# Hybrid layer: state-space chunks, forgetting attention, output projection and gated FFN

A Trainium2 kernel in Tile, and a series of changes to it. Each change is traced through the code, then its result is given.

The kernel walks four parts of 512 prompt tokens; the tile of sample tokens, `SMP`, joins part 0. In each part `a_head` normalises the inputs and `a_body` projects them, storing q, k, z and x blocks in DRAM tiles, with float32 values split into high and low halves for three matmuls. `attention` is a Python generator that interleaves `t_phase` of one head pair, `s_phase` of the next pair and a side queue of `ssd_chunk` generators, all sharing tagged slots of pool `b` and four `s` banks of PSUM. `sample_attention` handles the sample tokens after part 0's attention, and both branches write `mix_d`. `out_proj` reads `mix_d`, and the FFN follows in pools opened later; tracked reads and writes of tiles, together with slot releases, order the engines and DMA queues.

## The inputs

The reference program's inputs, by name, type and shape:

~~~text
x_prompt: float32 [1, 2048, 1024]
x_sample: float32 [8, 16, 1024]
cache_fox_k: float32 [1, 8, 512, 8, 64]
cache_fox_v: float32 [1, 8, 512, 8, 64]
cache_fox_logf: float32 [1, 8, 512, 8]
state_ssd: float32 [1, 8, 8, 64, 128]
state_ssd_conv: float32 [1, 8, 3, 1024]
state_ffn_conv: float32 [1, 8, 2, 5632]
norm1_g: float32 [1, 1024]
w_in: float32 [1, 1024, 3088]
ssd_conv_w: float32 [1, 4, 1024]
ssd_conv_b: float32 [1, 1024]
ssd_dt_bias: float32 [1, 8]
ssd_a_log: float32 [1, 8]
ssd_d: float32 [1, 8]
ssd_norm_g: float32 [1, 512]
fox_f_bias: float32 [1, 8]
w_out: float32 [1, 1024, 1024]
norm2_g: float32 [1, 1024]
w_up: float32 [1, 1024, 5632]
ffn_conv_w: float32 [1, 3, 5632]
ffn_conv_b: float32 [1, 5632]
w_down: float32 [1, 2816, 1024]
final_norm_g: float32 [1024]
~~~

## The kernel

This version passes the check below. Parts that the changes do not touch are left out, as marked.

~~~python
from contextlib import ExitStack
import concourse.bass as bass
import concourse.tile as tile
from concourse import mybir
from concourse.masks import make_identity
from concourse._compat import with_exitstack
F32 = mybir.dt.float32
F32R = mybir.dt.float32r
BF16 = mybir.dt.bfloat16
AF = mybir.ActivationFunctionType
ALU = mybir.AluOpType
AX = mybir.AxisListType
PSUM = bass.MemoryType.PSUM
DRAM = bass.MemoryType.DRAM
P = 128
D = 1024
KT = D // P
SEQ = 2048
NB = 8
NT = 16
PAST = 512
TOK = SEQ + NB * NT
NTILE = TOK // P
SMP = NTILE - 1
H = 8
HD = 64
FF = 2816
NFF = FF // P
EPS = 1e-6
NEG = -1.0e30
C_Z, C_X, C_DT, C_Q, C_K, C_V, C_F = 0, 512, 1536, 1544, 2056, 2568, 3080
PAD1 = 4
PAD2 = 2
NPART = 4
FPARTS = [
    [(0, 384, False), (384, 768, False)],
    [(768, 1152, False), (1152, 1536, False)],
    [(1536, 1920, False), (1920, 2048, True)],
]
GRP = 2
KB = 5
DQ = "sasa"
YB = 9
XB = 1
QB = 4
PB = 4
def win_width(w, pad, spad):
    return pad + (w[1] - w[0]) + ((spad + NT) * NB if w[2] else 0)
def win_tiles(w):
    return [c for c in range(w[0] // P, w[1] // P)] + ([SMP] if w[2] else [])
@with_exitstack
def hybrid_step(ctx: ExitStack, tc: tile.TileContext, i: dict, o: dict):
    nc = tc.nc
    V, S, G, T = nc.vector, nc.scalar, nc.gpsimd, nc.tensor
    dma, dW, dS, dA = ({"s": nc.sync, "a": nc.scalar, "g": nc.gpsimd}[x].dma_start for x in DQ)
    ctx.enter_context(nc.allow_non_contiguous_dma(reason="small layout moves"))
    dram = ctx.enter_context(tc.tile_pool(name="dram", bufs=1, space=DRAM))
    q1_d = dram.tile([H, 2, HD, SEQ], F32, name="q1_d")
    q2_d = dram.tile([H, 68, SEQ], F32, name="q2_d")
    k1_d = dram.tile([H, 2, HD, SEQ], F32, name="k1_d")
    k2_d = dram.tile([H, 68, SEQ], F32, name="k2_d")
    qs_d = dram.tile([4, P, P], F32, name="qs_d")
    z_d = dram.tile([NTILE, P, 512], F32, name="z_d")
    xb_d = dram.tile([NTILE, P, 8, P], F32, name="xb_d")
    mix_d = dram.tile([NTILE, P, KT, P], F32, name="mix_d")
    h_d = dram.tile([NTILE, P, D], F32, name="h_d")
    ac_d = dram.tile([NTILE, H, P], F32, name="ac_d")
    st_d = dram.tile([H, 4, 3, 512], F32, name="st_d")
    sf_d = dram.tile([2, NB, H, PAST], F32, name="sf_d")
    kT_d = o["p_fox_kT"]
    const = ctx.enter_context(tc.tile_pool(name="const", bufs=1))
    ident = const.tile([P, P], F32, name="ident")
    make_identity(nc, ident)
    mhalf = const.tile([P, 4], F32, name="mhalf")
    V.memset(mhalf, -0.5)
    B = ExitStack()
    cb = B.enter_context(tc.tile_pool(name="cb", bufs=1, side="right"))
    ones = cb.tile([P, P], F32, name="ones")
    V.memset(ones, 1.0)
    tri = cb.tile([P, P], F32, name="tri")
    G.affine_select(tri, ones, pattern=[[1, P]], compare_op=ALU.is_ge, fill=0.0, base=0, channel_multiplier=-1)
    blkb = cb.tile([P, NB], F32, name="blkb")
    V.tensor_reduce(blkb, ident.rearrange("p (t b) -> p b t", b=NB), op=ALU.add, axis=AX.X)
    blk2 = cb.tile([P, NT, NB], F32, name="blk2")
    V.tensor_copy(blk2, blkb[:, None, :].to_broadcast([P, NT, NB]))
    blk2 = blk2.rearrange("p t b -> p (t b)")
    btri = cb.tile([P, P], F32, name="btri")
    G.affine_select(btri, blk2, pattern=[[1, P]], compare_op=ALU.is_ge, fill=0.0, base=0, channel_multiplier=-1)
    o3 = ones.rearrange("p (b t) -> p b t", t=NT)
    bh3 = cb.tile([P, 8, NT], F32, name="bh3")
    G.affine_select(bh3, o3, pattern=[[-NT, 8], [0, NT]], compare_op=ALU.is_ge, fill=0.0, base=0, channel_multiplier=1)
    G.affine_select(bh3, bh3, pattern=[[NT, 8], [0, NT]], compare_op=ALU.is_ge, fill=0.0, base=NT - 1, channel_multiplier=-1)
    identb = cb.tile([P, P], BF16, name="identb")
    V.tensor_copy(identb, ident)
    maskT = cb.tile([P, P], BF16, name="maskT")
    V.memset(maskT, 0.0)
    G.affine_select(maskT, maskT, pattern=[[-1, P]], compare_op=ALU.is_ge, fill=NEG, base=0, channel_multiplier=1)
    cw1 = cb.tile([P, 8, 5], F32, name="cw1")
    dma(cw1, i["cw1"])
    V.tensor_scalar_mul(cw1, cw1, 0.5)
    g1c = cb.tile([P, KT], F32, name="g1c")
    dma(g1c, i["g1c"])
    b16 = cb.tile([P, 16], F32, name="b16")
    dma(b16[:, 0:8], i["ssd_dt_bias"][0:1, :].to_broadcast([P, 8]))
    dma(b16[:, 8:16], i["fox_f_bias"][0:1, :].to_broadcast([P, 8]))
    abc = cb.tile([P, 8], F32, name="abc")
    dma(abc, i["ssd_a_log"][0:1, :].to_broadcast([P, 8]))
    S.activation(abc, abc, AF.Exp)
    V.tensor_scalar_mul(abc, abc, -1.0)
    dbc = cb.tile([P, 8], F32, name="dbc")
    dma(dbc, i["ssd_d"][0:1, :].to_broadcast([P, 8]))
    ngB = cb.tile([P, 512], F32, name="ngB")
    dma(ngB, i["ssd_norm_g"][0:1, :].to_broadcast([P, 512]))
    cs1 = cb.tile([P, 8, 27], F32, name="cs1")
    dt_t = cb.tile([P, NTILE, 8], F32, name="dt_t")
    acs = cb.tile([P, NTILE, 8], F32, name="acs")
    te = cb.tile([P, NTILE, 8], F32, name="te")
    ea = cb.tile([P, NTILE, 8], F32, name="ea")
    dec = cb.tile([P, 16, 8], F32, name="dec")
    decs = cb.tile([P, NB, 8], F32, name="decs")
    car = cb.tile([P, 8], F32, name="car")
    V.memset(car, 0.0)
    nfs = cb.tile([8, 2, P], F32, name="nfs")
    sst = cb.tile([P, 512], F32, name="sst")
    V.memset(sst, 0.0)
    def split(src, hi, lo, heng, leng):
        if heng is S:
            S.copy(hi, src)
        else:
            heng.tensor_copy(hi, src)
        leng.tensor_sub(lo, src, hi.bitcast(F32))
    def rsq(ss, n):
        G.tensor_scalar(ss, ss, 1.0 / n, EPS, op0=ALU.mult, op1=ALU.add)
        G.tensor_tensor(ss, ss, mhalf[:, 0:ss.shape[1]], op=ALU.pow)
    def mm3(ps, whi, wlo, wt, W, n):
        for k in range(n):
            T.matmul(ps[:, :W], whi(k), wt[:, 0, k, :W], start=k == 0, stop=False)
            T.matmul(ps[:, :W], whi(k), wt[:, 1, k, :W], start=False, stop=False)
            T.matmul(ps[:, :W], wlo(k), wt[:, 0, k, :W], start=False, stop=k == n - 1)
    def h3(ap):
        return ap.rearrange("p (h d) -> p h d", h=8)
    def b8(ap):
        return ap.unsqueeze(2).to_broadcast([P, 8, 64])
    A = ExitStack()
    bp = B.enter_context(tc.tile_pool(name="b", bufs=1, side="right"))
    psb = B.enter_context(tc.tile_pool(name="psb", bufs=1, space=PSUM, side="right"))
    ap_ = A.enter_context(tc.tile_pool(name="a", bufs=1, reuse_waits="tile"))
    psa = A.enter_context(tc.tile_pool(name="psa", bufs=1, space=PSUM, reuse_waits="tile"))
    def at(shape, tag, bufs, dt=F32):
        return ap_.tile(shape, dt, tag=tag, name=tag, bufs=bufs)
    def mmt():
        return psa.tile([P, 512], F32, tag="mm", name="mm", bufs=2)
    def tpt():
        return psa.tile([P, 512], F32, tag="tp", name="tp", bufs=1)
    def bt_(shape, tag, bufs, dt=F32):
        return bp.tile(shape, dt, tag=tag, name=tag, bufs=bufs)
    def pss():
        return psb.tile([P, 512], F32, tag="s", name="s", bufs=4)
    sc1 = cb.tile([P, 8, 3, NB], F32, name="sc1")
# ... lines 160 to 177 left out
    def part_windows(p):
        t0 = p * 512
        return [(t0, t0 + 256, False), (t0 + 256, t0 + 512, p == 0)]
    def a_head(p, prev):
        res = []
        first = p == 0
        for e, w in enumerate(part_windows(p)):
            W = win_width(w, PAD1, 3)
            wt = at([P, 2, KT, W], f"nT{e}", 1, F32R)
            if prev is None:
                V.memset(wt[:, :, :, 0:PAD1].bitcast(F32), 0.0)
            else:
                pw, pt = prev
                ed = PAD1 + pw[1] - pw[0]
                V.tensor_copy(wt[:, :, :, 0:PAD1], pt[:, :, :, ed - PAD1:ed].bitcast(F32))
            groups = [(w[0] // P, 2, PAD1, i["xTw"][w[0] // 256])]
            if w[2]:
                sb = PAD1 + w[1] - w[0]
                V.memset(wt[:, :, :, sb:sb + 3 * NB].bitcast(F32), 0.0)
                groups.append((SMP, 1, sb + 3 * NB, i["xTs"]))
            for c0, n, col, xsrc in groups:
                N = n * P
                pr = tpt()
                if first:
                    xa = at([P, 2, KT, P], "cmw", 2).rearrange("p c k d -> p c (k d)")
                    dA(xa[:, 0:n], i["xr"][c0:c0 + n].rearrange("c p d -> p c d"))
                xTs = []
                for kk in range(0, KT, 4):
                    xT = at([P, 4, 256], "qk" if first else "xT", 2 if first else 1)
                    if first:
                        dma(xT[:, :, :N], xsrc[:, kk:kk + 4])
                    xTs.append(xT)
                for c in range(n):
                    ss = at([P, 2], "ss", 2)
                    if first:
                        S.activation(xa[:, c], xa[:, c], AF.Square, accum_out=ss[:, 0:1])
                    else:
                        for hf in range(2):
                            xt = at([P, 512], "xt", XB)
                            dA(xt, i["xr"][c0 + c][:, hf * 512:(hf + 1) * 512])
                            S.activation(xt, xt, AF.Square, accum_out=ss[:, hf:hf + 1])
                        V.tensor_add(ss[:, 0:1], ss[:, 0:1], ss[:, 1:2])
                    ss = ss[:, 0:1]
                    rsq(ss, D)
                    dg = at([P, P], "dg", 1)
                    V.tensor_scalar_mul(dg, ident, ss)
                    T.matmul(pr[:, c * P:(c + 1) * P], ones, dg, start=True, stop=True)
                for kk in range(0, KT, 4):
                    xT = xTs[kk // 4]
                    if not first:
                        dma(xT[:, :, :N], xsrc[:, kk:kk + 4])
                    for k in range(4):
                        V.scalar_tensor_tensor(xT[:, k, :N], xT[:, k, :N], g1c[:, kk + k:kk + k + 1], pr[:, :N],
                                               op0=ALU.mult, op1=ALU.mult)
                    split(xT[:, :, :N], wt[:, 0, kk:kk + 4, col:col + N], wt[:, 1, kk:kk + 4, col:col + N], S,
                          V if first and kk else G)
            prev = (w, wt)
            res.append(prev)
        wins_of[p] = res
        return prev
# ... lines 238 to 347 left out
    def a_body(p):
# ... lines 349 to 365 left out
        def use_v(half):
            def f(ps, c):
                vt = at([P, 256], "ev", 3)
                S.copy(vt, ps[:, 0:256])
                dS(o["v"][c][:, half * 256:(half + 1) * 256], vt)
                if half == 1:
                    V.tensor_copy(dtf[:, 4 if c == SMP else c % 4], ps[:, 256:272])
            return f
        def use_z(half):
            def f(ps, c):
                th = at([P, 256], "ev", 3)
                S.activation(th, ps[:, 0:256], AF.Tanh, scale=0.5)
                zt = at([P, 256], "ev", 3)
                V.scalar_tensor_tensor(zt, th, 1.0, ps[:, 0:256], op0=ALU.add, op1=ALU.mult)
                dS(z_d[c][:, half * 256:(half + 1) * 256], zt)
            return f
# ... lines 382 to 384 left out
        def load_cm(ct):
            raw = at([P, 4 * 272], "craw", 2)
            dW(raw[:, 0:D], i["w_cm"][ct])
            wc = at([P, 2, KT, P], "cmw", 2, F32R)
            split(raw[:, 0:D].rearrange("p (k c) -> p k c", c=P), wc[:, 0], wc[:, 1], S, G)
            return wc
        def proj_cm(ct, use):
            wc = load_cm(ct)
            for w, wt in wins:
                W = win_width(w, PAD1, 3)
                ps = mmt()
                mm3(ps, lambda k: wc[:, 0, k, :], lambda k: wc[:, 1, k, :], wt, W, KT)
                use(ps, w, W)
        def use_qk(kind, pair):
            sc = 0.125 if kind == 0 else 1.0
            sp = at([P, 2, 512], "qk", 2, F32R)
            def f(ps, w, W):
                n = w[1] - w[0]
                src = ps[:, PAD1:PAD1 + n]
                cc = slice(w[0] % 512, w[0] % 512 + n)
                S.activation(sp[:, 0, cc], src, AF.Copy, scale=sc)
                V.scalar_tensor_tensor(sp[:, 1, cc], src, sc, sp[:, 0, cc].bitcast(F32), op0=ALU.mult, op1=ALU.subtract)
                if kind:
                    kf = at([P, 256], "ev", 3)
                    S.copy(kf, src)
                    dS(kT_d[pair, :, w[0]:w[1]], kf)
                if w[2]:
                    st = at([P, 256], "ev", 3)
                    S.activation(st[:, 0:P], ps[:, W - P:W], AF.Copy, scale=sc)
                    dS((o["s_fox_kT"] if kind else qs_d)[pair], st[:, 0:P])
                if w[1] % 512:
                    return
                tt = slice(w[1] - 512, w[1])
                for e in range(2):
                    h = 2 * pair + e
                    hi, lo = (sp[e * 64:(e + 1) * 64, a].bitcast(F32) for a in range(2))
                    dS((k1_d if kind else q1_d)[h, 0, :, tt], hi)
                    dS((k1_d if kind else q1_d)[h, 1, :, tt], hi if kind else lo)
                    dS((k2_d if kind else q2_d)[h, 0:64, tt], lo if kind else hi)
            return f
        def use_x(ct):
            def f(ps, w, W):
                n = w[1] - w[0]
                ac = at([P, 384], "cac", 2)
                th = at([P, 384], "cth", 2)
                regs = [(1, 1, 0, n)]
                if w[2]:
                    regs.append((PAD1 + n, NB, n, P))
                off = n + (P if w[2] else 0)
                for a, st, of, cnt in regs:
                    av = ac[:, of:of + cnt]
                    S.activation(av, ps[:, a + 3 * st:a + 3 * st + cnt], AF.Identity, scale=cw1[:, ct, 3:4], bias=cw1[:, ct, 4:5])
                    for j in range(3):
                        V.scalar_tensor_tensor(av, ps[:, a + j * st:a + j * st + cnt], cw1[:, ct, j:j + 1], av,
                                               op0=ALU.mult, op1=ALU.add)
                    if of:
                        V.tensor_add(ac[:, of:of + 24], ac[:, of:of + 24], sc1[:, ct].rearrange("p t b -> p (t b)"))
                S.activation(th[:, :off], ac[:, :off], AF.Tanh)
                V.scalar_tensor_tensor(th[:, :off], th[:, :off], 1.0, ac[:, :off], op0=ALU.add, op1=ALU.mult)
                c0 = w[0] // P
                dS(xb_d[c0:c0 + 2, :, ct, :].rearrange("c p t -> p c t"), th[:, 0:256].rearrange("p (c t) -> p c t", t=P))
                if w[2]:
                    dS(xb_d[SMP, :, ct, :], th[:, 256:384])
                    V.tensor_copy(cs1[:, ct, 3:27], ps[:, W - 24:W])
                if w[1] == SEQ:
                    V.tensor_copy(cs1[:, ct, 0:3], ps[:, W - 3:W])
            return f
        for pair in range(4):
            proj_cm(pair, use_qk(0, pair))
            proj_cm(4 + pair, use_qk(1, pair))
        yield
        for ct in range(8):
            proj_cm(8 + ct, use_x(ct))
# ... lines 458 to 462 left out
    def ssd_chunk(c):
# ... lines 464 to 476 left out
        for g in range(2):
            T.matmul(pb[:, 256 + g * P:256 + (g + 1) * P], xb[:, 4 + g], xb[:, 6 + g], start=True, stop=True)
        yield
        bs = bt_([P, 512], "bs", 1)
        bt, sc = bs[:, 0:256], bs[:, 256:512].rearrange("p (g l) -> p g l", g=2)
        S.copy(bt, pb[:, 0:256])
        V.tensor_mul(sc, pb[:, 256:512].rearrange("p (g l) -> p g l", g=2),
                     (btri if smp else tri)[:, None, :].to_broadcast([P, 2, P]))
        yield
        sg4 = sg.rearrange("p (g h) l -> p g h l", g=2)
        V.tensor_mul(sg4, sg4, sc.unsqueeze(2).to_broadcast([P, 2, 4, P]))
        yield
        px = pss()
        for k in range(4):
# ... lines 491 to 496 left out
        G.tensor_mul(h3(xe), h3(xd), b8(te[:, c]))
        yield
        py = pss()
        for h in range(8):
            for hf in range(2):
                T.matmul(py[hf * 64:(hf + 1) * 64, h * 64:(h + 1) * 64], sg[:, h, hf * 64:(hf + 1) * 64],
                         xd[:, h * 64:(h + 1) * 64], start=True, stop=True)
        yield
        V.tensor_add(yt, yt, py)
        po = pss()
        if not smp:
            for g in range(2):
                T.matmul(po[:, g * 256:(g + 1) * 256], xb[:, 6 + g], sst[:, g * 256:(g + 1) * 256], start=True, stop=True)
            pn = pss()
            for g in range(2):
                T.matmul(pn[:, g * 256:(g + 1) * 256], bt[:, g * P:(g + 1) * P], xe[:, g * 256:(g + 1) * 256], start=True, stop=True)
            V.tensor_mul(h3(sst), h3(sst), b8(dec[:, c]))
            V.tensor_add(sst, sst, pn)
        else:
            for b in range(NB):
                yield
                s0 = bt_([P, 512], "yl", 2)
                dma(s0, i["s0T"][b])
                cm = bt_([P, 2, P], "cm", 1)
                V.memset(cm, 0.0)
                V.tensor_copy(cm.rearrange("p g (t b) -> p g t b", b=NB)[:, :, :, b],
                              xb[:, 6:8].rearrange("p g (t b) -> p g t b", b=NB)[:, :, :, b])
                for g in range(2):
                    T.matmul(po[:, g * 256:(g + 1) * 256], cm[:, g], s0[:, g * 256:(g + 1) * 256],
                             start=b == 0 and g == 0, stop=b == NB - 1 and g == 1, skip_group_check=True)
                xeb = bt_([P, 512], "pr", PB)
                V.tensor_scalar_mul(xeb, xe, blkb[:, b:b + 1])
                pn = pss()
                for g in range(2):
                    T.matmul(pn[:, g * 256:(g + 1) * 256], bt[:, g * P:(g + 1) * P], xeb[:, g * 256:(g + 1) * 256],
                             start=True, stop=True)
                V.tensor_mul(h3(s0), h3(s0), b8(decs[:, b]))
                V.tensor_add(s0, s0, pn)
                dS(o["s_ssdT"][b], s0)
        yield
        V.tensor_mul(h3(xd), h3(po), b8(ea[:, c]))
        V.tensor_add(yt, yt, xd)
        V.scalar_tensor_tensor(yt, yt, 0.5, zt, op0=ALU.mult, op1=ALU.mult)
        yield
        ss = bt_([P, 2], "ss", 2)
        for g in range(2):
            S.activation(xd[:, g * 256:(g + 1) * 256], yt[:, g * 256:(g + 1) * 256], AF.Square, accum_out=ss[:, g:g + 1])
        rsq(ss, 256)
        for g in range(2):
            gs = slice(g * 256, (g + 1) * 256)
            V.scalar_tensor_tensor(yt[:, gs], yt[:, gs], ss[:, g:g + 1], ngB[:, gs], op0=ALU.mult, op1=ALU.mult)
        yield
        pt = pss()
        for k in range(4):
            T.transpose(pt[:, k * P:(k + 1) * P], yt[:, k * P:(k + 1) * P], ident)
        S.copy(zt, pt)
        dS(mix_d[c, :, 0:4, :], zt.rearrange("p (k t) -> p k t", t=P))
        if c == SMP - 1:
            dS(o["p_ssdT"], sst)
    def load_k(h, kb):
        k12 = bt_([P, 2, 528], "k12", KB, F32R)
        cc = slice(kb * 512, (kb + 1) * 512)
        dma(k12[:, 0, 0:512].bitcast(F32), k1_d[h].rearrange("a d k -> (a d) k")[:, cc])
        dma(k12[0:68, 1, 0:512].bitcast(F32), k2_d[h, :, cc])
        return k12
    def load_v(pair, kb):
        vr = bt_([P, 4, P], "v", 2)
        dma(vr, o["v"][4 * kb:4 * kb + 4, :, pair * P:(pair + 1) * P].rearrange("c p d -> p c d"))
        return vr
    def load_q(h, qb):
        q12 = bt_([P, 2, 512], "q12", QB, F32R)
        cc = slice(qb * 512, (qb + 1) * 512)
        dma(q12[:, 0].bitcast(F32), q1_d[h].rearrange("a d k -> (a d) k")[:, cc])
        dma(q12[0:68, 1].bitcast(F32), q2_d[h, :, cc])
        return q12
    def s_phase(h, qb, done):
        q12 = load_q(h, qb)
        nm = bt_([P, 4, 4], "nm", 2)
        dn = bt_([P, 4, 4], "dn", 2)
        for kb in range(qb + 1):
            k12 = load_k(h, kb)
            for qi in range(4):
                W = (qi + 1) * P if kb == qb else 512
                ps = pss()
                qs = slice(qi * P, (qi + 1) * P)
                T.matmul(ps[:, :W], q12[:, 0, qs], k12[:, 0, :W], start=True, stop=False)
                T.matmul(ps[:, :W], q12[0:68, 1, qs], k12[0:68, 1, :W], start=False, stop=kb != qb)
                if kb == qb:
                    T.matmul(ps[:, W - P:W], identb, maskT, start=False, stop=True)
                V.tensor_reduce(nm[:, qi, kb:kb + 1], ps[:, :W], op=ALU.max, axis=AX.X, negate=True)
                S.activation(ps[:, :W], ps[:, :W], AF.Exp, bias=nm[:, qi, kb:kb + 1], accum_out=dn[:, qi, kb:kb + 1])
                yield
        nb = qb + 1
        rd = bt_([P, 3, 4], "rd", 2)
        M = bt_([P, 4], "M", 2)
        if nb > 1:
            V.tensor_reduce(M, nm[:, :, :nb], op=ALU.min, axis=AX.X)
            V.tensor_sub(nm[:, :, :nb], nm[:, :, :nb], M.unsqueeze(2).to_broadcast([P, 4, nb]))
            S.activation(nm[:, :, :nb], nm[:, :, :nb], AF.Exp, scale=-1.0)
            V.tensor_mul(dn[:, :, :nb], dn[:, :, :nb], nm[:, :, :nb])
            V.tensor_reduce(rd[:, 2], dn[:, :, :nb], op=ALU.add, axis=AX.X)
        else:
            V.tensor_copy(M, nm[:, :, 0])
            V.tensor_copy(rd[:, 2], dn[:, :, 0])
        V.reciprocal(rd[:, 2], rd[:, 2])
        mh = bt_([P, 2, 4], "mh", 2, F32R)
        split(M, mh[:, 0], mh[:, 1], V, V)
        V.tensor_copy(rd[:, 0:2], mh.bitcast(F32))
        pt = pss()
        T.transpose(pt[0:12, 0:128], rd.rearrange("p a c -> p (a c)"), ident)
        rr = bt_([12, P], "rr", 2)
        V.tensor_copy(rr, pt[0:12, 0:128])
        dS(st_d[h, qb].rearrange("a (c p) -> (a c) p", p=P), rr)
        dma(q12[66:68, 1].bitcast(F32), st_d[h, qb, 0:2])
        if h % 2 == 0:
            rdb_of[0] = bt_([P, 512], "rdb", 2)
        rdb = rdb_of[0]
        dma(rdb[(h % 2) * 64:(h % 2 + 1) * 64], st_d[h, qb, 2:3].to_broadcast([64, 512]))
        done.append((q12, rdb))
    rdb_of = [None]
    def t_phase(pair, qb, qq, rdb):
        pv = psb.tile([P, 512], F32, tag="pv", name="pv", bufs=1)
        order = [qb] + list(range(qb))
        late = None
        def weigh(vr, jj, of, prs, first, last):
            for e in range(2):
                T.matmul(pv[e * 64:(e + 1) * 64, of:512], vr[:, jj, e * 64:(e + 1) * 64], prs[e][:, :512 - of],
                         start=first, stop=last)
        for kb in order:
            kk = [load_k(2 * pair + e, kb) for e in range(2)]
            vr = load_v(pair, kb)
            for jj in range(4):
                of = jj * P if kb == qb else 0
                W = 512 - of
                js = slice(jj * P, (jj + 1) * P)
                prs = []
                for e in range(2):
                    ps = pss()
                    T.matmul(ps[:, :W], kk[e][:, 0, js], qq[e][:, 0, of:], start=True, stop=False)
                    T.matmul(ps[:, :W], kk[e][0:68, 1, js], qq[e][0:68, 1, of:], start=False, stop=kb != qb)
                    if kb == qb:
                        T.matmul(ps[:, 0:P], maskT, identb, start=False, stop=True)
                    pr = bt_([P, 528], "pr", PB)
                    S.activation(pr[:, :W], ps[:, :W], AF.Exp)
                    prs.append(pr)
                if late:
                    weigh(*late)
                late = (vr, jj, of, prs, kb == qb and jj == 0, kb == order[-1] and jj == 3)
                yield
        weigh(*late)
        yl = bt_([P, 512], "yl", 2)
        V.tensor_mul(yl, pv, rdb)
        dS(mix_d[4 * qb:4 * qb + 4, :, 4 + pair, :].rearrange("c p t -> p c t"), yl.rearrange("p (c t) -> p c t", t=P))
    def attention(p, others):
        def scores(pair, done):
            for e in range(2):
                yield from s_phase(2 * pair + e, p, done)
        cur = []
        for _ in scores(0, cur):
            pass
        for pair in range(4):
            if pair % 2 == 0:
                side = (None for g, _ in others[pair // 2] for _ in g)
                total = sum(n for _, n in others[pair // 2])
                units = 2 * 4 * (p + 1)
                k, given = 0, 0
            nxt = []
            ahead = scores(pair + 1, nxt) if pair < 3 else iter(())
            for _ in t_phase(pair, p, [c[0] for c in cur], cur[0][1]):
                next(ahead, None)
                next(ahead, None)
                k += 1
                while given < total * k // units:
                    next(side, None)
                    given += 1
            for _ in ahead:
                pass
            cur = nxt
            if pair % 2:
                for _ in side:
                    pass
                yield
    def sample_attention():
        ex = bt_([P, 8, NT], "yt", 1)
        keep = bt_([P, NT], "keep", 1)
        G.affine_select(ex, bh3, pattern=[[-NT, 8], [-1, NT]], compare_op=ALU.is_ge, fill=0.0, base=0, channel_multiplier=1)
        V.tensor_reduce(keep, ex.rearrange("p h t -> p t h"), op=ALU.add, axis=AX.X)
        sm = bt_([P, NT], "sm", 1)
# ... lines 685 to 694 left out
        HW = (PAST + NT) // 2
        par = bt_([P, 2], "par", 1)
        for e in range(2):
            V.tensor_reduce(par[:, e:e + 1], bh3[:, :, 0].rearrange("p (j e) -> p e j", e=2)[:, e], op=ALU.add, axis=AX.X)
        qTs = bt_([P, 4, P], "xd", 1)
        dma(qTs, qs_d.rearrange("j p t -> p j t"))
        kTs = bt_([P, 4, P], "yt", 1)
        dma(kTs, o["s_fox_kT"].rearrange("j p t -> p j t"))
        qbd = bt_([P, NB, 4, 2 * NT], "q12", QB)
        V.memset(qbd, 0.0)
        for e in range(2):
            rs = slice(e * 64, (e + 1) * 64)
            for j in range(4):
                V.tensor_copy(qbd[rs, :, j, e * NT:(e + 1) * NT], qTs[rs, j].rearrange("p (t b) -> p b t", b=NB))
        for b in range(NB):
            for a in range(2):
                dma(nfb[32 * a:32 * a + 8, 0:PAST].bitcast(F32), sf_d[a, b])
                V.tensor_copy(nfb[32 * a:32 * a + 8, PAST:], nfs[:, a].rearrange("p (t b) -> p b t", b=NB)[:, b])
            kT, vc = [], []
            for a in range(2):
                kt = bt_([P, 2, PAST + NT], "k12", KB)
                dma(kt[:, :, 0:PAST], i["ckT"][b, 2 * a:2 * a + 2].rearrange("j p k -> p j k"))
                V.tensor_copy(kt[:, :, PAST:], kTs.rearrange("p j (t b) -> p j b t", b=NB)[:, 2 * a:2 * a + 2, b])
                kT += [kt[:, 0], kt[:, 1]]
            vn = bt_([NT, 512], "yl", 2)
            dma(vn, o["v"][SMP].rearrange("(t b) d -> b t d", b=NB)[b])
            for a in range(2):
                vt = bt_([P, 2, 528], "k12", KB)
                dma(vt[:, :, 0:512], i["cv"][b, a * 256:(a + 1) * 256].rearrange("(c p) d -> p c d", p=P))
                vc += [vt[:, 0], vt[:, 1]]
            ps = [pss(), pss()]
            for e in range(2):
                cc = slice(e * HW, (e + 1) * HW)
                for j in range(4):
                    T.matmul(ps[e][32 * j:32 * j + 32, :HW], qbd[:, b, j], kT[j][:, cc], start=True, stop=False,
                             tile_position=(0, 32 * j))
                T.matmul(ps[e][:, :HW], eh, nfb[:, cc], start=False, stop=True)
            V.tensor_add(ps[1][:, HW - NT:HW], ps[1][:, HW - NT:HW], sm)
            nm = bt_([P, 8], "snm", 2)
            for e in range(2):
                V.tensor_reduce(nm[:, e:e + 1], ps[e][:, :HW], op=ALU.max, axis=AX.X, negate=True)
            V.tensor_tensor(nm[:, 2:3], nm[:, 0:1], nm[:, 1:2], op=ALU.min)
            pr = bt_([P, PAST + NT], "pr", PB)
            for e in range(2):
                S.activation(pr[:, e * HW:(e + 1) * HW], ps[e][:, :HW], AF.Exp, bias=nm[:, 2:3], accum_out=nm[:, 3 + e:4 + e])
# ... lines 740 to 745 left out
            pT = bt_([P, 512], "pr", PB)
            S.copy(pT, pk)
            pk = pss()
            T.transpose(pk[0:NT, 0:P], pr[:, PAST:], ident)
            pt5 = bt_([NT, P], "bs", 1)
            V.tensor_copy(pt5, pk[0:NT, 0:P])
            pz = pss()
            for c in range(5):
                for j in range(4):
                    js = slice(j * P, (j + 1) * P)
                    T.matmul(pz[32 * j:32 * j + 32, 0:P], pT[:, c * P + 32 * j:c * P + 32 * j + 32] if c < 4 else pt5[:, 32 * j:32 * j + 32],
                             vc[c][:, js] if c < 4 else vn[:, js], start=c == 0, stop=c == 4, tile_position=(0, 32 * j))
            zs = bt_([P, 64], "zs", 2)
            V.tensor_scalar_mul(zs, pz[:, 0:64], nm[:, 6:7])
            V.scalar_tensor_tensor(zs, pz[:, 64:128], nm[:, 7:8], zs, op0=ALU.mult, op1=ALU.add)
            pk = pss()
            T.transpose(pk[0:64, 0:P], zs, ident)
            V.tensor_copy(ys.rearrange("p h (t b) -> p h t b", b=NB)[:, :, :, b], pk[0:64, 0:P].rearrange("p (h t) -> p h t", t=NT))
        for h in range(H):
            dS(mix_d[SMP, (h % 2) * 64:(h % 2 + 1) * 64, 4 + h // 2, :], ys[:, h])
    def out_weights():
        wo = []
        for k in range(KT):
            raw = op.tile([P, D], F32, tag="raw", name="raw", bufs=2)
            dW(raw, i["w_out"][0, k * P:(k + 1) * P, :])
            w = op.tile([P, 2, D], F32R, tag="wo", name="wo", bufs=KT)
            split(raw, w[:, 0], w[:, 1], S, G)
            wo.append(w)
        return wo
    def out_proj(c):
        mr = op.tile([P, KT, P], F32, tag="raw", name="raw", bufs=2)
        dA(mr, mix_d[c])
        mx = op.tile([P, 2, KT, P], F32R, tag="mx", name="mx", bufs=2)
        split(mr, mx[:, 0], mx[:, 1], S, V)
        y = op.tile([P, D], F32, tag="y", name="y", bufs=1)
        dA(y, i["xr"][c])
        for e in range(2):
            cc = slice(e * 512, (e + 1) * 512)
            ps = pso.tile([P, 512], F32, tag="dn", name="dn")
            for k in range(KT):
                T.matmul(ps, mx[:, 0, k], wo[k][:, 0, cc], start=k == 0, stop=False)
                T.matmul(ps, mx[:, 0, k], wo[k][:, 1, cc], start=False, stop=False)
                T.matmul(ps, mx[:, 1, k], wo[k][:, 0, cc], start=False, stop=k == KT - 1)
            V.tensor_add(y[:, cc], y[:, cc], ps)
        dS(h_d[c], y)
    def rms2(xt, gB, dst):
        ss = tp.tile([P, 1], F32, tag="ss", name="ss")
        S.activation(dst, xt, AF.Square, accum_out=ss)
        rsq(ss, D)
        V.scalar_tensor_tensor(dst, xt, ss, gB, op0=ALU.mult, op1=ALU.mult)
    ys_ = {}
    nwin = []
    def prep(w):
        W = win_width(w, PAD2, 2)
        wt = nTp.tile([P, 2, KT, W], F32R, tag="nT", name="nT")
# ... lines 801 to 809 left out
        for c in win_tiles(w):
            col = PAD2 + c * P - w[0] if c != SMP else sb + 2 * NB
            y = yp.tile([P, D], F32, tag="y", name="y")
            dA(y, h_d[c])
            ys_[c] = y
            nt = tp.tile([P, D], F32, tag="nt", name="nt")
            rms2(y, g2B, nt)
            for kk in range(2):
                ptt = pst.tile([P, 4, P], F32, tag="tp", name="tp")
# ... lines 819 to 822 left out
    def load_w(src):
        raw = rp.tile([P, D], F32, tag="raw", name="raw")
        dW(raw, src)
        wr = bp3.tile([P, 2, D], F32R, tag="w", name="wr")
        split(raw, wr[:, 0], wr[:, 1], S, G)
        return wr
    def up(f, wg, ht, base, w, wt):
        W = win_width(w, PAD2, 2)
# ... lines 831 to 833 left out
        for e in range(2):
            ct = f + e * NFF
            ps = psm.tile([P, 512], F32, tag="mm", name="mm")
# ... lines 837 to 841 left out
            ac = tp.tile([P, 512], F32, tag=f"ac{e}", name="ac")
# ... lines 843 to 858 left out
    def down(g, tiles):
        for n, c in enumerate(tiles):
            for e in range(2):
                cc = slice(e * 512, (e + 1) * 512)
                ps = psd.tile([P, 512], F32, tag="dn", name="dn")
                ts_ = slice(n * P, (n + 1) * P)
                for x, (ht, wd) in enumerate(g):
                    T.matmul(ps, ht[:, 0, ts_], wd[:, 0, cc], start=x == 0, stop=False)
                    T.matmul(ps, ht[:, 0, ts_], wd[:, 1, cc], start=False, stop=False)
                    T.matmul(ps, ht[:, 1, ts_], wd[:, 0, cc], start=False, stop=x == len(g) - 1)
                V.tensor_add(ys_[c][:, cc], ys_[c][:, cc], ps)
    def finish(c):
        nt = tp.tile([P, D], F32, tag="nt", name="nt")
        rms2(ys_.pop(c), gfB, nt)
        dS(o["y"][c], nt)
    def ffn_part(x):
# ... lines 875 to 878 left out
        for f0 in range(0, NFF, GRP):
            fs = range(f0, f0 + GRP)
            hts, wgs = {}, {}
            def begin(f):
                hts[f] = bp3.tile([P, 2, len(tiles) * P], F32R, tag="w", name="wr")
                wgs[f] = [load_w(i["w_up"][f + e * NFF]) for e in range(2)]
            def one_up(f, k):
                up(f, wgs[f], hts[f], k * len(win_tiles(part[0])) * P, *wins[k])
            if f0 == 0 or f0 + GRP >= NFF:
                for f in fs:
                    begin(f)
                    one_up(f, 0)
                if f0 == 0 and x > 0:
                    prep(part[1])
                    wins.append(nwin[-1])
# ... lines 894 to 900 left out
            g = [(hts[f], load_w(i["w_down"][0, f * P:(f + 1) * P, :])) for f in fs]
            if f0 + GRP >= NFF and not last:
                prep(FPARTS[x + 1][0])
            down(g, tiles)
        if last:
            dS(o["conv2"], cs2)
        for c in tiles:
            finish(c)
    def chunks(*cs):
        return [(ssd_chunk(c), 18 if c == SMP else 10) for c in cs]
    prev = None
    for p in range(NPART):
        prev = a_head(p, prev)
        body = a_body(p)
        next(body)
        others = [[chunks(), chunks()], [chunks(SMP, 0), chunks(1, 2, 3)], [chunks(4, 5), chunks(6, 7)],
                  [chunks(8, 9, 10, 11), chunks(12, 13, 14, 15)]][p]
        att = attention(p, others)
        next(att)
        if p < NPART - 1:
            next(att)
        if p == 0:
            sample_attention()
        next(body)
    next(att)
    A.close()
    O = ExitStack()
    op = O.enter_context(tc.tile_pool(name="op", bufs=1, reuse_waits="tile"))
    pso = O.enter_context(tc.tile_pool(name="pso", bufs=3, space=PSUM, reuse_waits="tile"))
    wo = out_weights()
    for c in [SMP] + list(range(12)):
        out_proj(c)
    B.close()
    F = ExitStack()
    one = F.enter_context(tc.tile_pool(name="o3", bufs=1, side="right", reuse_waits="tile"))
    nTp = F.enter_context(tc.tile_pool(name="nT2", bufs=2, side="right", reuse_waits="tile"))
    yp = F.enter_context(tc.tile_pool(name="y3", bufs=YB, side="right", reuse_waits="tile"))
    tp = F.enter_context(tc.tile_pool(name="t3", bufs=2, side="right", reuse_waits="tile"))
    psm = F.enter_context(tc.tile_pool(name="psm3", bufs=3, space=PSUM, side="right", reuse_waits="tile"))
    pst = F.enter_context(tc.tile_pool(name="pst3", bufs=2, space=PSUM, side="right", reuse_waits="tile"))
    g2B = one.tile([P, D], F32, name="g2B")
    dA(g2B, i["norm2_g"][0:1, :].to_broadcast([P, D]))
    for w in FPARTS[0]:
        prep(w)
    for c in range(12, 16):
        out_proj(c)
    gfB = one.tile([P, D], F32, name="gfB")
    dA(gfB, i["final_norm_g"].rearrange("(a d) -> a d", a=1).to_broadcast([P, D]))
    cw2 = one.tile([P, 2 * NFF, 4], F32, name="cw2")
    dA(cw2, i["cw2"])
    s2 = tp.tile([P, 2 * NFF, 2, NB], F32, tag="nt", name="s2")
    dA(s2, i["st2"])
    sc2 = one.tile([P, 2 * NFF, 2, NB], F32, name="sc2")
    tm2 = tp.tile([P, 2 * NFF, NB], F32, tag="ac0", name="tm2")
# ... lines 955 to 959 left out
    cs2 = one.tile([P, 2 * NFF, 18], F32, name="cs2")
    O.close()
    rp = F.enter_context(tc.tile_pool(name="r3", bufs=3, reuse_waits="tile"))
    bp3 = F.enter_context(tc.tile_pool(name="b3", bufs=9, reuse_waits="tile"))
    psd = F.enter_context(tc.tile_pool(name="psd3", bufs=3, space=PSUM, reuse_waits="tile"))
# ... lines 965 to 970 left out
    def tiles_cm(w):
        n = w.shape[1] // P
        return w.reshape(KT, P, n, P).transpose(2, 1, 0, 3)
    def tiles_tm(w):
        return w.reshape(KT, P, w.shape[1]).transpose(1, 0, 2)
# ... lines 976 to 999 left out
_OUTS = [("y", (NTILE, P, D)), ("v", (NTILE, P, 512)), ("p_fox_kT", (4, P, SEQ)), ("s_fox_kT", (4, P, P)),
# ... lines 1001 to 1003 left out
    def sample(a):
        return a.reshape(NT, NB, *a.shape[1:]).swapaxes(0, 1)
# ... lines 1006 to 1020 left out
def kernel(**inputs):
# ... lines 1022 to 1027 left out
    for name, a in _lay_in(inputs).items():
        arrays[f"in_{name}"] = a
        ins[name] = nc.dram_tensor(f"in_{name}", a.shape, _mybir.dt.from_np(a.dtype), kind="ExternalInput").ap()
    for name, shape in _OUTS:
        outs[name] = nc.dram_tensor(f"out_{name}", shape, _mybir.dt.float32, kind="ExternalOutput").ap()
# ... lines 1033 to 1037 left out
~~~

## The check

Each version is built for the chip and then run in the instruction-level simulator with its race detector on. The run must end, and the outputs must be finite and agree with the reference within bounds. A version can fail by a data race (a PSUM bank conflict among them), a semaphore race, a deadlock, NaN or inf, wrong values, a read of memory that it has not written, or a refusal by the build. The simulator fills memory that was never written with NaN and refuses most reads of bytes that still belong to an earlier tile. Tile gives a tile its slot at its first write; tiles of one tag take their slots in the order in which the code first writes them, while other ready work may be reordered; a deadlock over slots is found when the kernel is built.

## Change 1, to the kernel above

~~~diff
--- before.py
+++ after.py
@@ -651,15 +651,15 @@
         def scores(pair, done):
             for e in range(2):
                 yield from s_phase(2 * pair + e, p, done)
+        rest = [x for g in others for x in [g]]
+        total = sum(n for _, n in rest)
+        side = (None for g, _ in rest for _ in g)
+        units = 4 * 4 * (p + 1)
+        k, given = 0, 0
         cur = []
         for _ in scores(0, cur):
             pass
         for pair in range(4):
-            if pair % 2 == 0:
-                side = (None for g, _ in others[pair // 2] for _ in g)
-                total = sum(n for _, n in others[pair // 2])
-                units = 2 * 4 * (p + 1)
-                k, given = 0, 0
             nxt = []
             ahead = scores(pair + 1, nxt) if pair < 3 else iter(())
             for _ in t_phase(pair, p, [c[0] for c in cur], cur[0][1]):
@@ -672,10 +672,8 @@
             for _ in ahead:
                 pass
             cur = nxt
-            if pair % 2:
-                for _ in side:
-                    pass
-                yield
+        for _ in side:
+            pass
     def sample_attention():
         ex = bt_([P, 8, NT], "yt", 1)
         keep = bt_([P, NT], "keep", 1)
@@ -730,6 +728,7 @@
                              tile_position=(0, 32 * j))
                 T.matmul(ps[e][:, :HW], eh, nfb[:, cc], start=False, stop=True)
             V.tensor_add(ps[1][:, HW - NT:HW], ps[1][:, HW - NT:HW], sm)
+            yield
             nm = bt_([P, 8], "snm", 2)
             for e in range(2):
                 V.tensor_reduce(nm[:, e:e + 1], ps[e][:, :HW], op=ALU.max, axis=AX.X, negate=True)
@@ -749,12 +748,14 @@
             T.transpose(pk[0:NT, 0:P], pr[:, PAST:], ident)
             pt5 = bt_([NT, P], "bs", 1)
             V.tensor_copy(pt5, pk[0:NT, 0:P])
+            yield
             pz = pss()
             for c in range(5):
                 for j in range(4):
                     js = slice(j * P, (j + 1) * P)
                     T.matmul(pz[32 * j:32 * j + 32, 0:P], pT[:, c * P + 32 * j:c * P + 32 * j + 32] if c < 4 else pt5[:, 32 * j:32 * j + 32],
                              vc[c][:, js] if c < 4 else vn[:, js], start=c == 0, stop=c == 4, tile_position=(0, 32 * j))
+            yield
             zs = bt_([P, 64], "zs", 2)
             V.tensor_scalar_mul(zs, pz[:, 0:64], nm[:, 6:7])
             V.scalar_tensor_tensor(zs, pz[:, 64:128], nm[:, 7:8], zs, op0=ALU.mult, op1=ALU.add)
@@ -906,27 +907,22 @@
             dS(o["conv2"], cs2)
         for c in tiles:
             finish(c)
-    def chunks(*cs):
-        return [(ssd_chunk(c), 18 if c == SMP else 10) for c in cs]
+    def chunks(p):
+        return [(ssd_chunk(c), 10) for c in range(4 * p, 4 * p + 4)]
     prev = None
     for p in range(NPART):
         prev = a_head(p, prev)
         body = a_body(p)
         next(body)
-        others = [[chunks(), chunks()], [chunks(SMP, 0), chunks(1, 2, 3)], [chunks(4, 5), chunks(6, 7)],
-                  [chunks(8, 9, 10, 11), chunks(12, 13, 14, 15)]][p]
-        att = attention(p, others)
-        next(att)
-        if p < NPART - 1:
-            next(att)
-        if p == 0:
-            sample_attention()
+        attention(p, ([(ssd_chunk(SMP), 18), (sample_attention(), 24)] if p == 1 else []) + (chunks(p - 1) if p else []))
         next(body)
-    next(att)
     A.close()
     O = ExitStack()
     op = O.enter_context(tc.tile_pool(name="op", bufs=1, reuse_waits="tile"))
     pso = O.enter_context(tc.tile_pool(name="pso", bufs=3, space=PSUM, reuse_waits="tile"))
+    for g, _ in chunks(NPART - 1):
+        for _ in g:
+            pass
     wo = out_weights()
     for c in [SMP] + list(range(12)):
         out_proj(c)
~~~

The change makes `attention` a plain function with one side queue, turns `sample_attention` into a generator queued in part 1, and runs the last four `ssd_chunk` calls after `A.close()`. Two things are to be checked: whether the `k12` tiles that `sample_attention` holds across its yields leave slots for `load_k`, and whether `qbd` and the q tiles of two pairs can share the `QB` slots of `q12`.

In part 1 `total` is 18 + 24 + 40 = 82 and `units` is 32, so after the seventh `t_phase` step the side queue has been given 82·7 // 32 = 17 resumes in all. `ssd_chunk(SMP)` prints sixteen yields, so the seventeenth resume enters `sample_attention`. The five `k12` slots then go two to `t_phase` (`kb` 0), one to `s_phase` of head 3 (`kb` 1) and two to the `kt` tiles. No slot is left for `vt`.

`QB = 4`: heads 0 and 1 feed the running `t_phase`, and fourteen resumes of `ahead`, at eight yields per head, have reached head 3. All four `q12` slots are held when `V.memset(qbd, 0.0)` needs one.

Heads 0 and 1 are still read by step eight, `jj` = 3. Its `ps = pss()` comes after `ps = [pss(), pss()]` in tag `s`, and those two tiles are first written by matmuls reading `qbd[:, b, j]`. Heads 2 and 3 wait for pair 1, later still. The matmuls that would free attention's three `k12` tiles stand behind the same `s` tiles. The circle is closed at the memset.

Verdict: it deadlocks.

Result: the version deadlocked.

~~~text
DeadlockException: Deadlock detected!
Tile q12_4452 (needed by I-4453, InstMemset from kernel.py::702) is waiting for a slot of tag 'q12' (without tag= or offset=, a tile's tag is its name) of pool 'b' (bufs=4); all of that tag's slots are held by q12_3865, q12_3940, q12_4035, q12_4286.
Tile v_4992 (needed by I-4993, InstDMACopy from kernel.py::564) is waiting for a slot of tag 'v' (without tag= or offset=, a tile's tag is its name) of pool 'b' (bufs=2); all of that tag's slots are held by v_4252, v_4623.
Tile k12_4474 (needed by I-4475, InstDMACopy from kernel.py::721) is waiting for a slot of tag 'k12' (without tag= or offset=, a tile's tag is its name) of pool 'b' (bufs=5); all of that tag's slots are held by k12_4246, k12_4249, k12_4401, k12_4466, k12_4469.
[cut]
~~~

## Change 2, to the kernel above

~~~diff
--- before.py
+++ after.py
@@ -651,15 +651,15 @@
         def scores(pair, done):
             for e in range(2):
                 yield from s_phase(2 * pair + e, p, done)
+        rest = [x for g in others for x in [g]]
+        total = sum(n for _, n in rest)
+        side = (None for g, _ in rest for _ in g)
+        units = 4 * 4 * (p + 1)
+        k, given = 0, 0
         cur = []
         for _ in scores(0, cur):
             pass
         for pair in range(4):
-            if pair % 2 == 0:
-                side = (None for g, _ in others[pair // 2] for _ in g)
-                total = sum(n for _, n in others[pair // 2])
-                units = 2 * 4 * (p + 1)
-                k, given = 0, 0
             nxt = []
             ahead = scores(pair + 1, nxt) if pair < 3 else iter(())
             for _ in t_phase(pair, p, [c[0] for c in cur], cur[0][1]):
@@ -672,10 +672,8 @@
             for _ in ahead:
                 pass
             cur = nxt
-            if pair % 2:
-                for _ in side:
-                    pass
-                yield
+        for _ in side:
+            pass
     def sample_attention():
         ex = bt_([P, 8, NT], "yt", 1)
         keep = bt_([P, NT], "keep", 1)
@@ -906,27 +904,24 @@
             dS(o["conv2"], cs2)
         for c in tiles:
             finish(c)
-    def chunks(*cs):
-        return [(ssd_chunk(c), 18 if c == SMP else 10) for c in cs]
+    def chunks(p):
+        return [(ssd_chunk(c), 10) for c in range(4 * p, 4 * p + 4)]
     prev = None
     for p in range(NPART):
         prev = a_head(p, prev)
         body = a_body(p)
         next(body)
-        others = [[chunks(), chunks()], [chunks(SMP, 0), chunks(1, 2, 3)], [chunks(4, 5), chunks(6, 7)],
-                  [chunks(8, 9, 10, 11), chunks(12, 13, 14, 15)]][p]
-        att = attention(p, others)
-        next(att)
-        if p < NPART - 1:
-            next(att)
+        attention(p, ([(ssd_chunk(SMP), 18)] if p == 1 else []) + (chunks(p - 1) if p else []))
         if p == 0:
             sample_attention()
         next(body)
-    next(att)
     A.close()
     O = ExitStack()
     op = O.enter_context(tc.tile_pool(name="op", bufs=1, reuse_waits="tile"))
     pso = O.enter_context(tc.tile_pool(name="pso", bufs=3, space=PSUM, reuse_waits="tile"))
+    for g, _ in chunks(NPART - 1):
+        for _ in g:
+            pass
     wo = out_weights()
     for c in [SMP] + list(range(12)):
         out_proj(c)
~~~

The change makes `attention` a plain function with one side queue for all four pairs, feeds it the previous part's chunks, and runs the last four after `A.close()`. Two things are to be checked: whether each `ssd_chunk` still follows the writes of `xb_d` and `z_d` and the `sst` update it needs, and whether the last chunks write `mix_d` before `out_proj` reads it.

`use_x` stores `xb_d` after the printed `yield` of `a_body`, and `use_z` of the same `a_body` stores `z_d`. Part p queues `chunks(p - 1)`, so both `next(body)` steps for those tiles precede `attention(p, ...)`. The sample columns belong to part 0, and `ssd_chunk(SMP)` is queued in part 1. `side` finishes one generator before starting the next, and `for _ in side:` empties it before `attention` returns. Hence `sst` sees chunks 0–3, 4–7 and 8–11 in order; the sample chunk works on `s0` and leaves `sst` alone.

Chunks 12–15 run in `for g, _ in chunks(NPART - 1):`, after the last `next(body)`. `A.close()` ends only pools `a` and `psa`; the printed chunk lines allocate through `bt_` and `pss`, whose pools stay open until `B.close()`. Four `s` banks, one `pv` and three of `pso` make eight. The stores `dS(mix_d[c, :, 0:4, :], ...)` stand before `wo = out_weights()`, and `dA(mr, mix_d[c])` reads the same DRAM tile, so the tracked dependency makes it wait for them.

Verdict: it passes the check.

Result: the version passed the check.

## Change 3, on top of change 2

~~~diff
--- before.py
+++ after.py
@@ -747,12 +747,14 @@
             T.transpose(pk[0:NT, 0:P], pr[:, PAST:], ident)
             pt5 = bt_([NT, P], "bs", 1)
             V.tensor_copy(pt5, pk[0:NT, 0:P])
+            yield
             pz = pss()
             for c in range(5):
                 for j in range(4):
                     js = slice(j * P, (j + 1) * P)
                     T.matmul(pz[32 * j:32 * j + 32, 0:P], pT[:, c * P + 32 * j:c * P + 32 * j + 32] if c < 4 else pt5[:, 32 * j:32 * j + 32],
                              vc[c][:, js] if c < 4 else vn[:, js], start=c == 0, stop=c == 4, tile_position=(0, 32 * j))
+            yield
             zs = bt_([P, 64], "zs", 2)
             V.tensor_scalar_mul(zs, pz[:, 0:64], nm[:, 6:7])
             V.scalar_tensor_tensor(zs, pz[:, 64:128], nm[:, 7:8], zs, op0=ALU.mult, op1=ALU.add)
@@ -911,9 +913,7 @@
         prev = a_head(p, prev)
         body = a_body(p)
         next(body)
-        attention(p, ([(ssd_chunk(SMP), 18)] if p == 1 else []) + (chunks(p - 1) if p else []))
-        if p == 0:
-            sample_attention()
+        attention(p, ([(ssd_chunk(SMP), 18), (sample_attention(), 24)] if p == 1 else []) + (chunks(p - 1) if p else []))
         next(body)
     A.close()
     O = ExitStack()
~~~

The change adds two yields to `sample_attention` and moves it from a direct call in part 0 to the side queue of part 1's `attention`, after `ssd_chunk(SMP)`. Two things are to be checked: whether `qbd` can hold a `q12` slot while `s_phase` and `t_phase` take theirs, and whether the `k12` and `pr` tiles live at the yields leave slots for the interleaved attention work.

`QB = 4`, and in part 1 `t_phase` of pair 0 reads the `q12` tiles of heads 0 and 1 while `ahead` loads those of heads 2 and 3. `total` is 82 and `units` is 32, so step seven brings the side queue to 82·7 // 32 = 17 resumes. After the sixteen printed yields of `ssd_chunk(SMP)`, the seventeenth enters `sample_attention`; head 3, eight yields after head 2, is already loaded. `V.memset(qbd, 0.0)` needs a fifth `q12` slot.

Heads 0 and 1 are freed by step eight, `jj` = 3. Its `ps = pss()` follows `ps = [pss(), pss()]` in tag `s`, and those tiles are first written by matmuls reading `qbd[:, b, j]`. Heads 2 and 3 are freed by pair 1, later. So `qbd` waits for itself.

The instructions on either side of the new yields never become ready. `k12` is full with two tiles of `t_phase`, one of `s_phase` and two `kt`, and the remaining readers of the first three stand behind the same `s` tiles. The sample's `pr` is an exponential of those unwritten `ps` tiles. Nothing outside the circle frees a slot.

Verdict: it deadlocks.

Result: the version deadlocked.

~~~text
DeadlockException: Deadlock detected!
Tile q12_4452 (needed by I-4453, InstMemset from kernel.py::702) is waiting for a slot of tag 'q12' (without tag= or offset=, a tile's tag is its name) of pool 'b' (bufs=4); all of that tag's slots are held by q12_3865, q12_3940, q12_4035, q12_4286.
Tile v_5167 (needed by I-5168, InstDMACopy from kernel.py::564) is waiting for a slot of tag 'v' (without tag= or offset=, a tile's tag is its name) of pool 'b' (bufs=2); all of that tag's slots are held by v_4252, v_4665.
Tile k12_4474 (needed by I-4475, InstDMACopy from kernel.py::721) is waiting for a slot of tag 'k12' (without tag= or offset=, a tile's tag is its name) of pool 'b' (bufs=5); all of that tag's slots are held by k12_4246, k12_4249, k12_4401, k12_4466, k12_4469.
[cut]
~~~

## Change 4, to the kernel above

~~~diff
--- before.py
+++ after.py
@@ -39,7 +39,6 @@
 ]
 GRP = 2
 KB = 5
-DQ = "sasa"
 YB = 9
 XB = 1
 QB = 4
@@ -52,7 +51,8 @@
 def hybrid_step(ctx: ExitStack, tc: tile.TileContext, i: dict, o: dict):
     nc = tc.nc
     V, S, G, T = nc.vector, nc.scalar, nc.gpsimd, nc.tensor
-    dma, dW, dS, dA = ({"s": nc.sync, "a": nc.scalar, "g": nc.gpsimd}[x].dma_start for x in DQ)
+    dma = dW = dS = nc.sync.dma_start
+    dA = nc.scalar.dma_start
     ctx.enter_context(nc.allow_non_contiguous_dma(reason="small layout moves"))
     dram = ctx.enter_context(tc.tile_pool(name="dram", bufs=1, space=DRAM))
     q1_d = dram.tile([H, 2, HD, SEQ], F32, name="q1_d")
~~~

The change drops the `DQ` string and binds the DMA helpers directly, which moves the `dW` weight loads from the scalar queue to the sync queue. Two things are to be checked: whether weight loads that wait for `craw` or `raw` slots can share the sync queue with `dma` and `dS` without a circular wait, and whether every use of `DQ` and the four helpers still resolves.

`load_cm` fills `craw`, two slots, through `dW`. A load waits for the `raw` two before it, which `split` reads with `S.copy` and `G.tensor_sub`. Those wait for a `cmw` slot, freed by an earlier `mm3`; that waits for an `mm` bank, freed by the reads in `use`, whose `ev` tiles are freed by earlier `dS` stores. Every link stands before the waiting load in the code. The Trainium skill's page "DMA: Bandwidth & Descriptors" puts a semaphore wait on the issuing sequencer, so a waiting load can delay later sync transfers, but none of those is in its chain. In `out_weights` two `raw` slots are emptied by `split` into `wo`, which has `KT` = 8 slots for eight tiles; `load_w` has three, emptied the same way.

`DQ` is printed at its definition and in `for x in DQ`, and both lines go. `dma = dW = dS = nc.sync.dma_start` and `dA = nc.scalar.dma_start` bind all four names in the same scope before their first use. The old string gave s, a, s, a, so only `dW` moves, and data dependencies are kept by completion semaphores rather than by queue choice.

Verdict: it passes the check.

Result: the version passed the check.

## Change 5, to the kernel above

~~~diff
--- before.py
+++ after.py
@@ -501,7 +501,6 @@
             for hf in range(2):
                 T.matmul(py[hf * 64:(hf + 1) * 64, h * 64:(h + 1) * 64], sg[:, h, hf * 64:(hf + 1) * 64],
                          xd[:, h * 64:(h + 1) * 64], start=True, stop=True)
-        yield
         V.tensor_add(yt, yt, py)
         po = pss()
         if not smp:
@@ -514,7 +513,6 @@
             V.tensor_add(sst, sst, pn)
         else:
             for b in range(NB):
-                yield
                 s0 = bt_([P, 512], "yl", 2)
                 dma(s0, i["s0T"][b])
                 cm = bt_([P, 2, P], "cm", 1)
@@ -533,7 +531,6 @@
                 V.tensor_mul(h3(s0), h3(s0), b8(decs[:, b]))
                 V.tensor_add(s0, s0, pn)
                 dS(o["s_ssdT"][b], s0)
-        yield
         V.tensor_mul(h3(xd), h3(po), b8(ea[:, c]))
         V.tensor_add(yt, yt, xd)
         V.scalar_tensor_tensor(yt, yt, 0.5, zt, op0=ALU.mult, op1=ALU.mult)
~~~

The change removes three yields from `ssd_chunk`: after the `py` matmuls, at each pass of the sample loop, and after that branch. Two things are to be checked: whether the eight `xeb` tiles can rotate through the `pr` slots while `t_phase` holds those in `late`, and whether `po` and the successive `pn` tiles fit in the `s` slots through the unbroken loop.

At a resume of the chunk, `t_phase` holds in `late` the two `pr` tiles of its last step; the `weigh` matmuls of the step before are already issued. `PB` = 4 leaves two slots. Each `xeb` is written by `V.tensor_scalar_mul(xeb, xe, blkb[:, b:b + 1])` and last read by the two `pn` matmuls of the same pass, so eight tiles rotate through two slots and never need `late` released. `s0` rotates likewise: `yl` has two slots and `dS(o["s_ssdT"][b], s0)` ends each use.

`py` is read by `V.tensor_add(yt, yt, py)` before the loop. `po` then holds one of the four `s` slots for eight passes, and each `pn` is emptied by `V.tensor_add(s0, s0, pn)` in its own pass. Score tiles have their `AF.Exp` issued already, so three slots serve `pn`. Every `s` tile is a full 2 KiB bank. The Trainium skill's page "PSUM — Partial Sum Buffer" limits a start flag's clearing to its own bank, so the starts on `pn` leave the sum in `po` intact until the multiply by `ea`.

Verdict: it passes the check.

Result: the version passed the check.
